# A change to a kernel

A Trainium2 kernel in raw Bass. Each change is traced through the code before it is run; then its result is given, and at the end why.

## The inputs

From the reference program:

~~~python
D_MODEL = 2048
BATCH = 1
SEQ = 256
DEPTH = 2
DEC_BATCH = 8
DEC_SEQ = 1
PAST_LEN = 256
PAGE_SIZE = 128
HS = 64
D_A = D_MODEL // 2
H_A = D_A // HS
R_W = 64
R_A = 64
R_V = 32
GN_EPS = 64e-5
HD = 64
D_B = D_MODEL // 2
H_B = D_B // HD
G_KV = 4
R_Q = H_B // G_KV
KV_W = G_KV * HD
CMP_LEN = 32
CMP_STRIDE = 16
CMP_HID = 128
SEL_LEN = 64
N_TOP = 16
WIN = 512
Q_BLOCK = 32
NUM_BUCKETS = 32
MAX_DIST = 128
SCALE = HD ** -0.5
A_COLS = 4 * D_A + R_W + R_A
B_COLS = 2 * D_B + 6 * KV_W + 3 * H_B
IN_COLS = A_COLS + B_COLS + 2 * D_MODEL
ALPHA = (2 * DEPTH) ** 0.25
BETA = (8 * DEPTH) ** -0.25
LN_EPS = 1e-5
NEG = -1e30
kernel_name = 'hybrid_rwkv7_nsa_decoder_step'
~~~

The reference program's inputs, by name, type and shape:

~~~text
x_prompt: float32 [1, 256, 2048]
x_sample: float32 [8, 1, 2048]
cache_kv: float32 [2, 20, 128, 4, 4, 64]
cache_win_kv: float32 [2, 8, 256, 2, 4, 64]
state_wkv: float32 [2, 8, 16, 64, 64]
state_shift: float32 [2, 8, 4224]
page_table: int32 [8, 2]
w_in: float32 [2, 2048, 11952]
mu_shift: float32 [2, 4224]
rw_w0: float32 [2, 1024]
rw_w2: float32 [2, 64, 1024]
rw_a0: float32 [2, 1024]
rw_a2: float32 [2, 64, 1024]
rw_kk: float32 [2, 1024]
rw_ka: float32 [2, 1024]
rw_rk: float32 [2, 16, 64]
rw_gn_g: float32 [2, 1024]
rw_gn_b: float32 [2, 1024]
rw_v0: float32 [1, 1024]
rw_v1: float32 [1, 1024, 32]
rw_v2: float32 [1, 32, 1024]
cmp_w1: float32 [2, 2, 2048, 128]
cmp_b1: float32 [2, 2, 128]
cmp_w2: float32 [2, 2, 128, 64]
cmp_b2: float32 [2, 2, 64]
rel_bias: float32 [32, 16]
w_up_a: float32 [2, 1024, 2048]
w_up_b: float32 [2, 1024, 2048]
w_out: float32 [2, 2048, 2048]
ln_g: float32 [2, 2048]
ln_b: float32 [2, 2048]
~~~

## The kernel

This version passes the check below. Parts that the changes do not touch are left out, as marked.

~~~python
import math
from contextlib import ExitStack
import numpy as np
import concourse.bass as bass
from concourse import mybir
F32 = mybir.dt.float32
I32 = mybir.dt.int32
ALU = mybir.AluOpType
ACT = mybir.ActivationFunctionType
AX = mybir.AxisListType
P = 128
D = 2048
KT = D // P
SEQ, NB = 256, 8
T = SEQ + NB
DEPTH = 2
HD = 64
NG, NH = 4, 16
R0, K0, V0, LO, Z0 = 0, 8, 16, 24, 25
Q0, KV0, GL, ZB0 = 33, 41, 53, 54
A_TILES = 33
H_TILES = 62
C = 64
NCH = SEQ // C
NPAIR = 8
LEVELS = 5
NBLK = 15
NSQ = NB + 1
KEYS = SEQ + 1
A_COLS = 4224
GL_COL = 6784
TAIL_COL = GL_COL + 48
NEG = -1e30
ALPHA = (2 * DEPTH) ** 0.25
LN_EPS, GN_EPS = 1e-5, 64e-5
DECAY = -math.exp(-0.5)
SCALE = HD ** -0.5
MU, PW0, PA0, PKK, PKA, PRK, PGG, PGB, PV0 = 0, 33, 41, 49, 57, 65, 73, 81, 89
LNG, LNB, CB1, B2K = 97, 113, 129, 131
N_PAR = 132
OM, W0H, A0H, V0H, KA1 = 0, 33, 41, 49, 57
N_DER = 65
IDENT, ONES, BLOCK, STRICT, INCL, LV0 = 0, 1, 2, 3, 4, 5
N_MATS = 11
SEL_W = 98 + P
SELT_C = N_MATS * P + SEQ + 2 + SEL_W
MASK_C = SELT_C + 2 * P
N_CONST = MASK_C + NB * NB
TILES = ([("lo", LO)] + [("v", V0 + i) for i in range(8)] + [("k", K0 + i) for i in range(8)] + [("r", R0 + i) for i in range(8)]
         + [("z", Z0 + i) for i in range(8)] + [("kv", KV0 + i) for i in range(12)] + [("gl", GL)] + [("q", Q0 + i) for i in range(8)]
         + [("zb", ZB0 + i) for i in range(8)] + [("ga", i) for i in range(16)] + [("gb", i) for i in range(16)]
         + [("up", i) for i in range(16)] + [("out", i) for i in range(16)])
N_TILES = len(TILES)
FIRST = {}
for number, (kind, _) in enumerate(TILES):
    FIRST.setdefault(kind, number)
BEHIND = {"low": 12, "bon": 6, "a1": 4, "tok": 10, "x2": 3}
# ... lines 58 to 61 left out
def plan():
    upto = {}
    for L in range(DEPTH):
        first = L * N_TILES * KT
        m = upto[L, "start"] = first + (FIRST["r"] + 1) * KT
        m = upto[L, "ss"] = m + 10
        m = upto[L, "bc"] = m + 10
        for hp in range(NPAIR):
            m = upto[L, hp, "need"] = max(m, first + (FIRST["r"] + hp + 1) * KT)
            for name, n in BEHIND.items():
                m = upto[L, hp, name] = min(m + n, first + FIRST["ga"] * KT)
        upto[L, "mixers"] = first + FIRST["ga"] * KT
        upto[L, "gates"] = first + FIRST["up"] * KT
        upto[L, "up"] = first + FIRST["out"] * KT
        upto[L, "out"] = first + N_TILES * KT
    return upto
UPTO = plan()
def bucket(d):
    if d < 16:
        return max(d, 0)
    return min(31, 16 + int(math.log(d / 16) / math.log(8) * 16 + 1e-9))
def constants():
# ... lines 84 to 91 left out
    scan = np.tile((np.arange(SEQ) % C != 0)[None], (P, 1))
# ... lines 93 to 95 left out
    mask = np.tile(np.eye(NB).reshape(1, NB * NB), (P, 1))
    parts = mats + [scan, rows, sel, selt, mask]
    return np.concatenate([np.asarray(m, np.float32) for m in parts], 1)
class Steps:
    def __init__(self, sem, rounds):
        self.sem, self.value, self.passed, self.names = sem, {}, [0], []
        for it, names in enumerate(rounds):
            for name in names.split():
                self.names.append((it, name))
                self.value[it, name] = len(self.names)
            self.passed.append(len(self.names))
        self.k = 0
    def done(self, ins, it, name):
        assert self.names[self.k] == (it, name), ((it, name), self.names[self.k])
        self.k += 1
        ins.then_inc(self.sem, 1)
def hybrid_trunk(nc, ins, outs):
    (x_t, w_all, par, sht, lora, v2w, v1, b2v, toep, bs, states, c_cmp, c_sel, c_win, w1d, w2d, page_table, c_mats, pick) = ins
    (y_t, kv_t, win_old, wkv_prompt, shift_t, wkv_sample) = outs
    n_phys = c_cmp.shape[1]
    with ExitStack() as ctx:
        def sb(name, shape, dt=F32):
            return ctx.enter_context(nc.sbuf_tensor(name, shape, dt))
        def sem(name):
            return ctx.enter_context(nc.semaphore(name))
        XT = sb("XT", [P, KT, T])
        H = sb("H", [P, H_TILES, T])
        WT = sb("WT", [P, 2, KT, P])
        CM = sb("CM", [P, N_CONST])
        PICK = sb("PICK", [48, 48])
        TOEP = sb("TOEP", [P, NH, 2 * P])
        BS = sb("BS", [NH, KEYS + NBLK])
        PT = sb("PT", [P, DEPTH, N_PAR])
        PD = sb("PD", [P, DEPTH, N_DER])
        SHT = sb("SHT", [P, DEPTH, A_TILES, NB])
        SHO = sb("SHO", [P, A_TILES, NB + 1])
        VF = sb("VF", [P, 8, T])
        VT = sb("VT", [P, 3, 4 * P])
        GT = sb("GT", [P, 2, 48])
        GS = sb("GS", [NH, 3, NB])
        KCT = sb("KCT", [P, 2, NSQ * NBLK])
        KNVC = sb("KNVC", [P, NSQ * 4 * HD])
        KN = KNVC[:, 0:8 * T].rearrange("p (t n) -> p t n", n=T)
        VC = KNVC[0:NBLK, :].rearrange("p (s n) -> p s n", n=4 * HD)
# ... lines 140 to 143 left out
        PAGES = sb("PAGES", [1, 2 * NB], I32)
        ARENA_N = 11860
        ARENA = sb("ARENA", [P, ARENA_N])
        used = [0]
        def fresh():
            used[0] = 0
        def take(rows, *shape):
            n = int(np.prod(shape))
            a = ARENA[0:rows, used[0]:used[0] + n]
            used[0] += n
            assert used[0] <= ARENA_N, used
            if len(shape) == 2:
                a = a.rearrange("p (a b) -> p a b", b=shape[1])
            if len(shape) == 3:
                a = a.rearrange("p (a b c) -> p a b c", b=shape[1], c=shape[2])
            return a
        PB = ctx.enter_context(nc.psum_tensor("PB", [P, 8, 512], F32))
        def cm(i, n=1):
            return CM[:, i * P:(i + n) * P]
        SCAN = CM[:, N_MATS * P:N_MATS * P + SEQ]
        ROWOK = CM[:, N_MATS * P + SEQ:N_MATS * P + SEQ + 1]
        ident = cm(IDENT)
        def to_row(k):
            at = SELT_C - SEL_W + 98 - (32 * (k % 4) + 2 * (k // 4))
            return CM[:, at:at + P]
        def from_row(k):
            j, v = k % 4, k // 4
            return slice(32 * j, 32 * j + 32), CM[32 * j:32 * j + 32, SELT_C + v * P:SELT_C + v * P + P]
        MASK = CM[0:NH, MASK_C:MASK_C + NB * NB].rearrange("p (b n) -> p b n", n=NB)
        fresh()
        TLO, VV1, SQ = take(P, T), take(32, T), take(P, 8, T)
        RN = take(P, T)
        used[0] -= 9 * T
        TH, XX = ARENA[:, used[0]:used[0] + 3 * T].rearrange("p (a b) -> p a b", b=T), take(P, 8, P)
        LW, AV, CS = take(P, T), take(P, 2, T), take(P, SEQ)
        GP, GI = take(P, NCH, C + 1), take(P, SEQ)
        TMP, BB, KP, RK, VS = (take(P, T) for _ in range(5))
        KF = RK
        AR = take(P, NCH, 2, C)
        BT, KTT, BC, KC = (take(P, SEQ) for _ in range(4))
        LT, RB, AK, RKK, YY = (take(P, 4, P) for _ in range(5))
        LM = take(P, 4, P)
        TOK = take(P, 3, 2, P)
        RS, US = take(P, 2, C), take(P, 2, C)
        ST = take(P, 2, P)
        SV = take(P, 6, C)
        fresh()
        S4, M4 = take(P, C, C), take(P, C, C)
        VEC, SA, YS, YS2 = take(P, 6, C), take(P, C), take(P, C), take(C, P)
        fresh()
        SQG, TZ, GNR = take(P, 8, T), take(P, 8, T), take(P, T)
        fresh()
        CTX = take(P, NSQ, NG, P)
        W1D, W2 = take(P, 16, P), take(P, HD)
        HX, HY, HT = take(P, 2, 270), take(P, 2, 270), take(P, 2, 270)
        SG = take(48, T)
        fresh()
        QS, KD, KCD, VG, VCG = take(P, 2, T), take(P, 2, SEQ), take(P, 16), take(P, 4, HD), take(NBLK, HD)
        SS, SC, NM, RSM, RR, CG = take(P, 2, 3 * P), take(P, 2, 16), take(P, 2, 3), take(P, 2, 3), take(P, 2, 3), take(P, 2, 3)
        PTS, PCT = take(P, 2, 3 * P), take(NBLK, SEQ)
        SVB, SVW = take(P, 4, 256), take(P, 4, 256)
        KTS, QALL, QBD = take(P, 4, 2, KEYS), take(P, 32, NB), take(P, 2, NH)
        SAS, SCS, VCB, KCB = take(NH, 2, KEYS), take(NH, 16), take(NBLK, 256), take(P, 2, NBLK)
        NMS, RSS, RRS, CGS = take(NH, 3), take(NH, 3), take(NH, 3), take(NH, 3)
        SNEW = take(NH, 2, NB)
        PTT, PNT, PCC, OALL = take(P, 64), take(NB, 32), take(NBLK, NH), take(P, 32, NB)
        fresh()
        LSQ, LST = take(P, KT, T), take(P, T)
        d_const, d_par, d_toep, d_lora, d_w1, d_page = (sem(n) for n in (
            "const_loaded", "params_loaded", "bias_loaded", "lora_loaded", "cmp_loaded", "pages_loaded"))
        d_state, d_pt = (sem(n) for n in ("states_loaded", "page_table_loaded"))
        d_x = [sem(f"x_loaded{q}") for q in range(4)]
        d_att = [sem("att_loaded0"), sem("att_loaded1")]
        st_shift, st_kv, st_wkv, st_swkv, st_win, st_y = (sem(n) for n in (
            "shift_stored", "kv_stored", "wkv_stored", "sample_wkv_stored", "window_copied", "y_stored"))
        w_in_slot = [[sem(f"weights_in_slot{s}{h}") for h in "ab"] for s in range(2)]
        tile_done = [sem("tile_done0"), sem("tile_done1")]
        tile_out = [sem("tile_out0"), sem("tile_out1")]
        scaled = sem("tile_scaled")
        S = {}
        def steps(phase, rounds, **engines):
            for e, names in engines.items():
                S[phase + "_" + e] = Steps(sem(phase + "_" + e), [names(i) if callable(names) else names for i in range(rounds)])
        lv = range(1, LEVELS + 1)
        ch = range(NCH)
        steps("par", 1, v="om half ka")
# ... lines 230 to 235 left out
        steps("mix", DEPTH, a="tanh v gates pick", t="v0 v1 v2 v3 gates pick", v="gate")
        steps("mixv", DEPTH, a="v0 v1 v2")
        steps("rs", DEPTH, t="vec y", v="vec m1 sa w m2 s1 m3 s2 m4 y y2 out")
        steps("gn", DEPTH, t="mu mu2 var bc bc2", v="yc yc2 eps rs yn yn2 aff bon sz out", a="sq sq2 sqrt tanh")
# ... lines 240 to 246 left out
        steps("zb", DEPTH, a="tanh", v="sz out")
        steps("up", DEPTH * 16, v="a b")
        steps("xa", DEPTH, a="scale")
        steps("ln", DEPTH, t="mu var", v="yc eps rs yn aff", a="sq sqrt")
        def on(eng, key, it, name):
            eng.wait_ge(S[key].sem, S[key].value[it, name])
        def before(eng, key, it):
            if S[key].passed[it]:
                eng.wait_ge(S[key].sem, S[key].passed[it])
        def mark(key, it, ins, name):
            S[key].done(ins, it, name)
        def projected(eng, L, kind, i=0):
            n = L * N_TILES + FIRST[kind] + i
            eng.wait_ge(tile_out[n % 2], n // 2 + 1)
        def all_projected(eng, L, kind, i):
            n = L * N_TILES + FIRST[kind] + i
            eng.wait_ge(tile_out[n % 2], n // 2 + 1)
            eng.wait_ge(tile_out[1 - n % 2], (n - 1) // 2 + 1)
        def a_tile(L, kind, t):
            return VF[:, t - V0, :] if kind == "v" and L == 0 else H[:, t, :]
        block = ctx.enter_context(nc.Block())
        @block.sync
        def _(sp):
            for q in range(4):
                sp.dma_start(XT[:, 4 * q:4 * q + 4, :], x_t[:, 4 * q:4 * q + 4, :]).then_inc(d_x[q], 16)
            for n in range(DEPTH * N_TILES):
                L, i = divmod(n, N_TILES)
                s, u = n % 2, n // 2
                if u:
                    sp.wait_ge(tile_done[s], u)
                for half in range(2):
                    sp.dma_start(WT[:, s, 8 * half:8 * half + 8, :], w_all[L, i, :, 8 * half:8 * half + 8, :]).then_inc(w_in_slot[s][half], 16)
        @block.gpsimd
        def _(po):
            def dma(out, in_, s):
                po.dma_start(out, in_).then_inc(s, 16)
# ... lines 283 to 292 left out
            dma(TOEP[:, :, :], toep, d_toep)
            po.wait_ge(d_pt, 16)
            for L in range(DEPTH):
                dma(win_old[L], c_win[L], st_win)
# ... lines 297 to 309 left out
                on(po, "rw_a", (L + 1) * NPAIR - 1, f"o{NCH - 1}")
                po.wait_ge(st_wkv, (L + 1) * NPAIR * 32)
                dma(S4[:, :, :], states[L], d_state)
                on(po, "rs_v", L, "s2")
                dma(wkv_sample[L], S4[:, :, :], st_swkv)
                on(po, "gn_v", L, "out")
                for kd in range(2):
                    ik = L * 2 + kd
                    if kd:
                        on(po, "cm_t", ik - 1, "out")
                    dma(W1D[:, :, :], w1d[L, kd], d_w1)
                    dma(W2[:, :], w2d[L, kd], d_w1)
# ... lines 322 to 325 left out
                on(po, "cm_v", L * 2 + 1, "out")
# ... lines 327 to 337 left out
            dma(y_t, XT[:, :, :], st_y)
            po.wait_ge(st_y, 16)
            po.wait_ge(st_shift, DEPTH * 16)
            po.wait_ge(st_kv, DEPTH * 16)
            po.wait_ge(st_win, DEPTH * 16)
            po.wait_ge(st_wkv, DEPTH * NPAIR * 32)
            po.wait_ge(st_swkv, DEPTH * 16)
        @block.tensor
        def _(pe):
            mm, tr = nc.tensor.matmul, nc.tensor.transpose
            at = [0]
            def transpose(out, in_):
                return tr(out, in_, ident[0:in_.shape[0], 0:in_.shape[0]])
            def project(*place):
                while at[0] < UPTO[place]:
                    n, k = divmod(at[0], KT)
                    L, i = divmod(n, N_TILES)
                    kind, t = TILES[i]
                    s, u = n % 2, n // 2
                    if k == 0:
                        pe.wait_ge(w_in_slot[s][0], 16 * (u + 1))
                        if u:
                            pe.wait_ge(tile_out[s], u)
                        if kind == "lo" and L:
                            on(pe, "ln_v", L - 1, "aff")
                        if kind == "out" and t < 2:
                            all_projected(pe, L, "up", 15)
                    if n == 0 and k % 4 == 0:
                        pe.wait_ge(d_x[k // 4], 16)
                    if k == 8:
                        pe.wait_ge(w_in_slot[s][1], 16 * (u + 1))
                    m, bank, start, stop = P, 6 + s, k == 0, k == KT - 1
                    if kind == "up":
                        x = H[:, (Z0 if k < 8 else ZB0 - 8) + k, :]
                        bank, start, stop = (6 if k < 8 else 4) + s, k % 8 == 0, k % 8 == 7
                    elif kind == "out":
                        x = H[:, k, :]
                    else:
                        x = XT[:, k, :]
                        m = 48 if kind == "gl" else P
                    ins = mm(PB[0:m, bank, 0:T], WT[:, s, k, 0:m], x, start=start, stop=stop)
                    if k == KT - 1:
                        ins.then_inc(tile_done[s], 1)
                    at[0] += 1
            for L in range(DEPTH):
# ... lines 383 to 409 left out
                    def wait(*pairs):
                        for key, name in pairs:
                            on(pe, key, it, name)
# ... lines 413 to 505 left out
                for n, t in enumerate((6, 7, 10, 11)):
# ... lines 507 to 513 left out
                on(pe, "mix_v", L, "gate")
# ... lines 515 to 520 left out
                for q in range(6):
                    ins = transpose(PB[0:C, q // 4, (q % 4) * P:(q % 4) * P + P], SV[:, q, :])
                mark("rs_t", L, ins, "vec")
                on(pe, "rs_v", L, "y2")
                on(pe, "mix_a", L, "v")
# ... lines 526 to 531 left out
                on(pe, "gn_v", L, "yc")
# ... lines 533 to 535 left out
                on(pe, "gn_a", L, "sq")
# ... lines 537 to 541 left out
                on(pe, "gn_v", L, "rs")
# ... lines 543 to 546 left out
                on(pe, "gn_v", L, "yn")
# ... lines 548 to 551 left out
                on(pe, "gn_v", L, "yn2")
                for kd in range(2):
                    ik = L * 2 + kd
                    on(pe, "cm_a", ik, "ctx")
                    pe.wait_ge(d_w1, (ik + 1) * 32)
                    pe.wait_ge(d_page, (ik + 1) * NB * 32)
                    for s in range(16):
                        for gp in range(2):
# ... lines 560 to 562 left out
                    on(pe, "cm_v", ik, "g")
                    hx = HX.rearrange("p a (s g n) -> p a s g n", g=2, n=NBLK)
# ... lines 565 to 574 left out
                for g2 in range(2):
                    it = L * 2 + g2
                    for e in range(2):
                        for j in range(4):
# ... lines 579 to 595 left out
                            on(pe, "ap_v", it, f"ps{e}{j}")
# ... lines 597 to 602 left out
                            on(pe, "ap_a", it, f"pt{e}{j}")
# ... lines 604 to 611 left out
                before(pe, "ap_v", L * 2 + 2)
                for b in range(NB):
# ... lines 614 to 625 left out
                    on(pe, "as_v", it, "ps")
# ... lines 627 to 632 left out
                    on(pe, "as_a", it, "pt")
# ... lines 634 to 643 left out
                on(pe, "zb_v", L, "out")
# ... lines 645 to 657 left out
        def _(sc):
            act = nc.scalar.activation
            at = [0]
            def copy(out, in_):
                return act(out, in_, ACT.Copy)
            def take_out(*place):
                while (at[0] + 1) * KT <= UPTO[place]:
                    n = at[0]
                    L, i = divmod(n, N_TILES)
                    kind, t = TILES[i]
                    s, u = n % 2, n // 2
                    at[0] += 1
                    if kind in ("up", "out"):
                        continue
                    sc.wait_ge(tile_done[s], u + 1)
                    psum = PB[:, 6 + s, 0:T]
                    if kind in ("lo", "v", "k", "r", "z"):
                        if kind == "lo" and L == 0:
                            on(sc, "par_v", 0, "om")
                        act(a_tile(L, kind, t), psum, ACT.Copy, scale=PD[:, L, OM + t:OM + t + 1]).then_inc(scaled, 1)
                    elif kind in ("kv", "q", "zb"):
                        copy(H[:, t, :], psum).then_inc(tile_out[s], 1)
                    elif kind == "gl":
                        copy(H[0:48, t, :], PB[0:48, 6 + s, 0:T]).then_inc(tile_out[s], 1)
                    else:
                        if kind == "gb" and t == 0:
                            sc.wait_ge(st_kv, 16 * (L + 1))
                        act(H[:, t if kind == "ga" else Q0 + t, :], psum, ACT.Tanh, scale=0.5).then_inc(tile_out[s], 1)
            for L in range(DEPTH):
# ... lines 687 to 701 left out
                    def wait(*pairs):
                        for key, name in pairs:
                            on(sc, key, it, name)
# ... lines 705 to 756 left out
                if L:
                    before(sc, "as_t", L * NB)
                for n in range(4):
# ... lines 760 to 762 left out
                    if n < 3:
                        mark("mixv_a", L, ins, f"v{n}")
                mark("mix_a", L, ins, "v")
# ... lines 766 to 769 left out
                sc.wait_ge(st_swkv, (L + 1) * 16)
# ... lines 771 to 774 left out
                on(sc, "gn_v", L, "eps")
                mark("gn_a", L, act(GNR[:, :], GNR[:, :], ACT.Sqrt), "sqrt")
                mark("gn_a", L, act(TZ[:, :, :], H[:, Z0:Z0 + 8, :], ACT.Tanh, scale=0.5), "tanh")
                on(sc, "gn_v", L, "out")
                for kd in range(2):
                    ik = L * 2 + kd
                    if kd:
                        on(sc, "cm_t", ik - 1, "out")
                    for g in range(NG):
                        tile = H[(g % 2) * HD:(g % 2) * HD + HD, KV0 + 2 * kd + g // 2, 0:SEQ].rearrange("p (n two) -> p two n", two=2)
                        for par in range(2):
                            ins = copy(CTX[par * HD:par * HD + HD, NB, g, :], tile[:, par, :])
                    mark("cm_a", ik, ins, "ctx")
                    on(sc, "cm_v", ik, "x4")
                    mark("cm_a", ik, act(HT[:, :, :], HY[:, :, :], ACT.Tanh, scale=0.7978845608028654), "th")
                for g2 in range(2):
                    it = L * 2 + g2
                    for e in range(2):
# ... lines 793 to 807 left out
                        for j in range(4):
# ... lines 809 to 816 left out
                            on(sc, "ap_t", it, f"pt{e}{j}")
                            mark("ap_a", it, copy(PTS[:, :, :], PB[:, 3:5, 0:3 * P]), f"pt{e}{j}")
                for b in range(NB):
# ... lines 820 to 826 left out
                    on(sc, "as_t", it, "pt")
# ... lines 828 to 830 left out
                on(sc, "as_v", (L + 1) * NB - 1, "o")
# ... lines 832 to 842 left out
        def _(ve):
            tt, ts, stt = nc.vector.tensor_tensor, nc.vector.tensor_scalar, nc.vector.scalar_tensor_tensor
            cp, red, recip = nc.vector.tensor_copy, nc.vector.tensor_reduce, nc.vector.reciprocal
            at, mixed = [0], [0]
            def spread(a, *shape):
                return a.broadcast_to(list(shape))
            def mix(*place):
                while (at[0] + 1) * KT <= UPTO[place]:
                    n = at[0]
# ... lines 852 to 869 left out
            for L in range(DEPTH):
                def own(key, name):
                    on(ve, key, L, name)
# ... lines 873 to 892 left out
                for hp in range(NPAIR):
                    it = L * NPAIR + hp
                    def wait(*names):
                        for n in names:
                            key, name = n if isinstance(n, tuple) else ("rw_v", n)
                            on(ve, key, it, name)
                    def v(name, ins):
                        mark("rw_v", it, ins, name)
                    def par(col):
                        return PT[:, L, col + hp:col + hp + 1]
# ... lines 903 to 946 left out
                    def masked(out, bank, x, m):
                        for q in range(2):
                            src = PB[:, bank + q, :].rearrange("p (a c x n) -> p x a c n", a=2, x=2, n=C)[:, x]
                            ins = tt(o4(out[:, 2 * q:2 * q + 2]), src, spread(m4(m), P, 2, 2, C), ALU.mult)
                        return ins
# ... lines 952 to 980 left out
                    if it:
                        ve.wait_ge(st_wkv, it * 32)
                    v("st", nc.vector.memset(ST[:, :, :], 0.0))
                    for c in ch:
# ... lines 985 to 1001 left out
                across = lambda q: spread(VEC[:, q:q + 1, :], P, C, C)
                down = lambda x: spread(x.unsqueeze(2), P, C, C)
                s4, m4_ = S4[:, :, :], M4[:, :, :]
                ve.wait_ge(d_state, (L + 1) * 16)
                own("rs_v", "vec")
                mark("rs_v", L, tt(m4_, s4, across(4), ALU.mult), "m1")
                own("rs_v", "m1")
                mark("rs_v", L, red(SA[:, :], m4_, AX.X, ALU.add), "sa")
                mark("rs_v", L, tt(s4, s4, across(1), ALU.mult), "w")
                own("rs_v", "w")
                mark("rs_v", L, tt(m4_, down(SA[:, :]), across(5), ALU.mult), "m2")
                own("rs_v", "m2")
                mark("rs_v", L, tt(s4, s4, m4_, ALU.subtract), "s1")
                own("rs_v", "s1")
                mark("rs_v", L, tt(m4_, down(VEC[:, 3, :]), across(2), ALU.mult), "m3")
                own("rs_v", "m3")
                mark("rs_v", L, tt(s4, s4, m4_, ALU.add), "s2")
                own("rs_v", "s2")
                mark("rs_v", L, tt(m4_, s4, across(0), ALU.mult), "m4")
                own("rs_v", "m4")
                mark("rs_v", L, red(YS[:, :], m4_, AX.X, ALU.add), "y")
                own("rs_v", "y")
# ... lines 1024 to 1055 left out
                    def wait2(*pairs):
                        for key, name in pairs:
                            on(ve, key, ik, name)
# ... lines 1059 to 1080 left out
                    def wait3(*pairs):
                        for key, name in pairs:
                            on(ve, key, it, name)
# ... lines 1084 to 1134 left out
                    def wait4(*pairs):
                        for key, name in pairs:
                            on(ve, key, it, name)
# ... lines 1138 to 1179 left out
                for i in range(16):
# ... lines 1181 to 1183 left out
                    ga, gb = H[:, i, :], H[:, Q0 + i, :]
                    ve.wait_ge(tile_done[s], u + 1)
                    if i == 0:
                        all_projected(ve, L, "gb", 15)
                    mark("up_v", it, stt(ga, ga, 1.0, PB[:, 6 + s, 0:T], ALU.add, ALU.mult), "a")
                    mark("up_v", it, stt(gb, gb, 1.0, PB[:, 4 + s, 0:T], ALU.add, ALU.mult), "b")
                    on(ve, "up_v", it, "b")
                    tt(ga, ga, gb, ALU.add).then_inc(tile_out[s], 1)
                own("xa_a", "scale")
                for i in range(16):
                    n = L * N_TILES + FIRST["out"] + i
                    s, u = n % 2, n // 2
                    x = XT[:, i, :]
                    ve.wait_ge(tile_done[s], u + 1)
                    stt(x, PB[:, 6 + s, 0:T], 0.5, x, ALU.mult, ALU.add).then_inc(tile_out[s], 1)
                own("ln_t", "mu")
                mark("ln_v", L, stt(XT[:, :, :], spread(PB[:, 0:1, 0:T], P, KT, T), -1.0 / D, XT[:, :, :], ALU.mult, ALU.add), "yc")
# ... lines 1201 to 1219 left out
    for n, (kind, t) in enumerate(TILES):
# ... lines 1221 to 1238 left out
    v0 = np.broadcast_to(i["rw_v0"], (DEPTH, 8 * P))
# ... lines 1240 to 1273 left out
    pick = np.zeros((48, 3, 16), f)
# ... lines 1275 to 1294 left out
OUTPUTS = [(P, KT, T), (DEPTH, P, 12, T), (DEPTH, NB, P, 4, 256), (DEPTH, NPAIR, P, C), (DEPTH, P, A_TILES, NB + 1),
           (DEPTH, P, C, C)]
def kernel(**inputs):
# ... lines 1298 to 1301 left out
    arrays, ins, outs = {}, [], []
    for name, a in packed({k: _np.asarray(v) for k, v in inputs.items()}).items():
        arrays[f"in_{name}"] = a
        ins.append(nc.dram_tensor(f"in_{name}", a.shape, mybir.dt.from_np(a.dtype), kind="ExternalInput").ap())
    for i, shape in enumerate(OUTPUTS):
        outs.append(nc.dram_tensor(f"out_{i}", shape, F32, kind="ExternalOutput").ap())
# ... lines 1308 to 1311 left out
~~~

## The check

Each version is built for the chip and then run in the instruction-level simulator with its race detector on. The run must end, and the outputs must be finite and agree with the reference within bounds. A version can fail by a data race, a semaphore race, a deadlock, NaN or inf, wrong values, a read of memory that it has not written, or a refusal by the build. The simulator fills memory that was never written with NaN and refuses most reads of bytes that still belong to an earlier tile.

## Change 1, to the kernel above

~~~diff
--- before.py
+++ after.py
@@ -48,17 +48,24 @@
 N_CONST = MASK_C + NB * NB
 TILES = ([("lo", LO)] + [("v", V0 + i) for i in range(8)] + [("k", K0 + i) for i in range(8)] + [("r", R0 + i) for i in range(8)]
          + [("z", Z0 + i) for i in range(8)] + [("kv", KV0 + i) for i in range(12)] + [("gl", GL)] + [("q", Q0 + i) for i in range(8)]
-         + [("zb", ZB0 + i) for i in range(8)] + [("ga", i) for i in range(16)] + [("gb", i) for i in range(16)]
+         + [("zb", ZB0 + i) for i in range(8)] + [("gb", i) for i in range(16)] + [("ga", i) for i in range(16)]
          + [("up", i) for i in range(16)] + [("out", i) for i in range(16)])
 N_TILES = len(TILES)
 FIRST = {}
 for number, (kind, _) in enumerate(TILES):
     FIRST.setdefault(kind, number)
+GB_AT = [*range(V0, V0 + 9), KV0 + 6, KV0 + 7, KV0 + 10, KV0 + 11, GL, KV0, KV0 + 1]
 BEHIND = {"low": 12, "bon": 6, "a1": 4, "tok": 10, "x2": 3}
 BEHIND.update({f"y{j}": 2 for j in range(1, LEVELS + 1)})
 BEHIND.update({f"z{j}": 4 for j in range(1, LEVELS + 1)})
 for chunk in range(NCH):
     BEHIND.update({f"r{chunk}": 2, f"u{chunk}": 2, f"s{chunk}": 3})
+BEHIND_MIX = {"v0": 5, "v1": 5, "v2": 5, "v3": 5, "vec": 110, "mu": 4, "mu2": 5, "sq": 0, "var": 16, "gbc": 5, "bc2": 26,
+              "h0": 12, "out0": 48, "h1": 12, "out1": 0}
+for head in range(NH):
+    BEHIND_MIX.update({f"sc{head}": 6, f"pt{head}": 3, f"o{head}": 2})
+for sample in range(NB):
+    BEHIND_MIX.update({f"sc_s{sample}": 4, f"pt_s{sample}": 2, f"o_s{sample}": 2})
 def plan():
     upto = {}
     for L in range(DEPTH):
@@ -69,8 +76,10 @@
         for hp in range(NPAIR):
             m = upto[L, hp, "need"] = max(m, first + (FIRST["r"] + hp + 1) * KT)
             for name, n in BEHIND.items():
-                m = upto[L, hp, name] = min(m + n, first + FIRST["ga"] * KT)
-        upto[L, "mixers"] = first + FIRST["ga"] * KT
+                m = upto[L, hp, name] = min(m + n, first + FIRST["gb"] * KT)
+        m = upto[L, "mixers"] = first + FIRST["gb"] * KT
+        for name, n in BEHIND_MIX.items():
+            m = upto[L, name] = min(m + n, first + FIRST["up"] * KT)
         upto[L, "gates"] = first + FIRST["up"] * KT
         upto[L, "up"] = first + FIRST["out"] * KT
         upto[L, "out"] = first + N_TILES * KT
@@ -188,15 +197,14 @@
         ST = take(P, 2, P)
         SV = take(P, 6, C)
         fresh()
-        S4, M4 = take(P, C, C), take(P, C, C)
+        S4, M4 = take(P, C, C), take(P, C // 2, C)
         VEC, SA, YS, YS2 = take(P, 6, C), take(P, C), take(P, C), take(C, P)
+        CTX = take(P, NSQ, NG, P)
+        W2, SG = take(P, HD), take(48, T)
         fresh()
-        SQG, TZ, GNR = take(P, 8, T), take(P, 8, T), take(P, T)
-        fresh()
-        CTX = take(P, NSQ, NG, P)
-        W1D, W2 = take(P, 16, P), take(P, HD)
+        TZ, W1D, SQG, GNR = take(P, 8, T), take(P, 16, P), take(P, 8, T), take(P, T)
+        used[0] -= 9 * T
         HX, HY, HT = take(P, 2, 270), take(P, 2, 270), take(P, 2, 270)
-        SG = take(48, T)
         fresh()
         QS, KD, KCD, VG, VCG = take(P, 2, T), take(P, 2, SEQ), take(P, 16), take(P, 4, HD), take(NBLK, HD)
         SS, SC, NM, RSM, RR, CG = take(P, 2, 3 * P), take(P, 2, 16), take(P, 2, 3), take(P, 2, 3), take(P, 2, 3), take(P, 2, 3)
@@ -211,7 +219,8 @@
         LSQ, LST = take(P, KT, T), take(P, T)
         d_const, d_par, d_toep, d_lora, d_w1, d_page = (sem(n) for n in (
             "const_loaded", "params_loaded", "bias_loaded", "lora_loaded", "cmp_loaded", "pages_loaded"))
-        d_state, d_pt = (sem(n) for n in ("states_loaded", "page_table_loaded"))
+        d_state = [sem("states_loaded0"), sem("states_loaded1")]
+        d_pt, d_w2 = sem("page_table_loaded"), sem("cmp_out_loaded")
         d_x = [sem(f"x_loaded{q}") for q in range(4)]
         d_att = [sem("att_loaded0"), sem("att_loaded1")]
         st_shift, st_kv, st_wkv, st_swkv, st_win, st_y = (sem(n) for n in (
@@ -233,10 +242,10 @@
               a="th exp sv tok x2 " + " ".join(f"y{j}" for j in lv) + " " + " ".join(f"r{c} u{c} o{c}" for c in ch),
               v=lambda it: ("lw one gate cum " + ("vd vg vm " if it >= NPAIR else "") + "kb kf kp rk at rt bt kt bc kc bon lt rb ak rkk x0 x1 lm1 "
                             + " ".join(f"lm{j + 1} z{j}" for j in range(1, LEVELS)) + f" z{LEVELS} st " + " ".join(f"s{c}" for c in ch)))
-        steps("mix", DEPTH, a="tanh v gates pick", t="v0 v1 v2 v3 gates pick", v="gate")
-        steps("mixv", DEPTH, a="v0 v1 v2")
-        steps("rs", DEPTH, t="vec y", v="vec m1 sa w m2 s1 m3 s2 m4 y y2 out")
-        steps("gn", DEPTH, t="mu mu2 var bc bc2", v="yc yc2 eps rs yn yn2 aff bon sz out", a="sq sq2 sqrt tanh")
+        steps("mix", DEPTH, a="tanh gates pick", t="v0 v1 v2 v3 gates pick", v="gate")
+        steps("mixv", DEPTH, a="v0 v1 v2 v3")
+        steps("rs", DEPTH, t="vec y", v="vec " + " ".join(f"m1{h} sa{h} w{h} m2{h} s1{h} m3{h} s2{h} m4{h} y{h}" for h in range(2)) + " y2 out")
+        steps("gn", DEPTH, t="mu mu2 var bc bc2", v="yc yc2 eps rs yn yn2 aff bon sz out", a="sq sq2 tanh sqrt")
         steps("cm", DEPTH * 2, a="ctx th", t="h out", v="x x2 x3 x4 g out")
         steps("ap", DEPTH * 2, a=" ".join(f"stg{e} " + " ".join(f"exp{e}{j} pt{e}{j}" for j in range(4)) for e in range(2)),
               t=" ".join(f"sc{e}{j} pt{e}{j} o{e}{j}" for e in range(2) for j in range(4)),
@@ -309,20 +318,27 @@
                 before(po, "rw_t", (L + 1) * NPAIR)
                 on(po, "rw_a", (L + 1) * NPAIR - 1, f"o{NCH - 1}")
                 po.wait_ge(st_wkv, (L + 1) * NPAIR * 32)
-                dma(S4[:, :, :], states[L], d_state)
-                on(po, "rs_v", L, "s2")
-                dma(wkv_sample[L], S4[:, :, :], st_swkv)
-                on(po, "gn_v", L, "out")
-                for kd in range(2):
-                    ik = L * 2 + kd
-                    if kd:
-                        on(po, "cm_t", ik - 1, "out")
-                    dma(W1D[:, :, :], w1d[L, kd], d_w1)
-                    dma(W2[:, :], w2d[L, kd], d_w1)
+                halves = [slice(h * C // 2, (h + 1) * C // 2) for h in range(2)]
+                for h, i in enumerate(halves):
+                    dma(S4[:, i, :], states[L, :, i, :], d_state[h])
+                def load_pages(kd):
                     for b in range(NB):
                         for pg in range(2):
                             page = po.value_load(PAGES[0:1, b * 2 + pg:b * 2 + pg + 1], min_val=0, max_val=n_phys - 1)
                             dma(CTX[:, b, :, pg * HD:pg * HD + HD], c_cmp[L, page, kd], d_page)
+                dma(W2[:, :], w2d[L, 0], d_w2)
+                load_pages(0)
+                for h, i in enumerate(halves):
+                    on(po, "rs_v", L, f"s2{h}")
+                    dma(wkv_sample[L, :, i, :], S4[:, i, :], st_swkv)
+                on(po, "rs_v", L, "out")
+                po.wait_ge(st_swkv, (L + 1) * 32)
+                dma(W1D[:, :, :], w1d[L, 0], d_w1)
+                on(po, "cm_t", L * 2, "h")
+                dma(W1D[:, :, :], w1d[L, 1], d_w1)
+                load_pages(1)
+                on(po, "cm_t", L * 2, "out")
+                dma(W2[:, :], w2d[L, 1], d_w2)
                 on(po, "cm_v", L * 2 + 1, "out")
                 for b in range(NB):
                     it = L * NB + b
@@ -341,7 +357,7 @@
             po.wait_ge(st_kv, DEPTH * 16)
             po.wait_ge(st_win, DEPTH * 16)
             po.wait_ge(st_wkv, DEPTH * NPAIR * 32)
-            po.wait_ge(st_swkv, DEPTH * 16)
+            po.wait_ge(st_swkv, DEPTH * 32)
         @block.tensor
         def _(pe):
             mm, tr = nc.tensor.matmul, nc.tensor.transpose
@@ -511,6 +527,7 @@
                         transpose(PB[:, 2, q * P:q * P + P], H[:, KV0 + t, q * P:q * P + P])
                     ins = transpose(PB[0:NB, 2, SEQ:SEQ + P], H[:, KV0 + t, SEQ:T])
                     mark("mix_t", L, ins, f"v{n}")
+                    project(L, f"v{n}")
                 on(pe, "mix_v", L, "gate")
                 for t in range(2):
                     ins = transpose(PB[:, 4, t * 48:t * 48 + 48], SG[:, t * P:t * P + P])
@@ -521,46 +538,54 @@
                 for q in range(6):
                     ins = transpose(PB[0:C, q // 4, (q % 4) * P:(q % 4) * P + P], SV[:, q, :])
                 mark("rs_t", L, ins, "vec")
+                project(L, "vec")
                 on(pe, "rs_v", L, "y2")
-                on(pe, "mix_a", L, "v")
+                on(pe, "mixv_a", L, "v3")
                 mark("rs_t", L, transpose(PB[:, 2, 0:C], YS2[:, :]), "y")
                 on(pe, "mix_a", L, "pick")
                 on(pe, "rs_v", L, "out")
                 for k in range(6):
                     ins = mm(PB[:, k, 0:T], cm(BLOCK), H[:, R0 + k, :], start=True, stop=True)
                 mark("gn_t", L, ins, "mu")
+                project(L, "mu")
                 on(pe, "gn_v", L, "yc")
                 for k in range(6, 8):
                     ins = mm(PB[:, k - 6, 0:T], cm(BLOCK), H[:, R0 + k, :], start=True, stop=True)
                 mark("gn_t", L, ins, "mu2")
+                project(L, "mu2")
                 on(pe, "gn_a", L, "sq")
                 for k in range(8):
                     if k == 6:
                         on(pe, "gn_a", L, "sq2")
                     ins = mm(PB[:, 2, 0:T], to_row(k), SQG[:, k, :], start=k == 0, stop=k == 7)
                 mark("gn_t", L, ins, "var")
+                project(L, "var")
                 on(pe, "gn_v", L, "rs")
                 for k in range(6):
                     rows, sel = from_row(k)
                     ins = mm(PB[:, k, 0:T], sel, GNR[rows, :], start=True, stop=True)
                 mark("gn_t", L, ins, "bc")
+                project(L, "gbc")
                 on(pe, "gn_v", L, "yn")
                 for k in range(6, 8):
                     rows, sel = from_row(k)
                     ins = mm(PB[:, k - 6, 0:T], sel, GNR[rows, :], start=True, stop=True)
                 mark("gn_t", L, ins, "bc2")
+                project(L, "bc2")
                 on(pe, "gn_v", L, "yn2")
                 for kd in range(2):
                     ik = L * 2 + kd
                     on(pe, "cm_a", ik, "ctx")
-                    pe.wait_ge(d_w1, (ik + 1) * 32)
+                    pe.wait_ge(d_w1, (ik + 1) * 16)
                     pe.wait_ge(d_page, (ik + 1) * NB * 32)
                     for s in range(16):
                         for gp in range(2):
                             ins = mm(PB[:, gp, 0:2 * NSQ * NBLK], W1D[:, s, :],
                                      CTX[:, :, 2 * gp:2 * gp + 2, s:s + 8 * (NBLK - 1) + 1:8], start=s == 0, stop=s == 15)
                     mark("cm_t", ik, ins, "h")
+                    project(L, f"h{kd}")
                     on(pe, "cm_v", ik, "g")
+                    pe.wait_ge(d_w2, (ik + 1) * 16)
                     hx = HX.rearrange("p a (s g n) -> p a s g n", g=2, n=NBLK)
                     if kd == 0:
                         for g in range(NG):
@@ -572,6 +597,7 @@
                                 ins = mm(PB[0:NBLK, 1 + s // 2, (s % 2) * 256 + g * HD:(s % 2) * 256 + g * HD + HD],
                                          hx[:, g // 2, s, g % 2, :], W2[:, :], start=True, stop=True)
                     mark("cm_t", ik, ins, "out")
+                    project(L, f"out{kd}")
                 for g2 in range(2):
                     it = L * 2 + g2
                     for e in range(2):
@@ -593,6 +619,8 @@
                                 ins = mm(PB[:, 2, t * 16:t * 16 + NBLK], QS[rj, j // 2, t * P:t * P + P], KCD[rj, 0:NBLK],
                                          start=True, stop=True)
                             mark("ap_t", it, ins, f"sc{e}{j}")
+                            head = g2 * 8 + e * 4 + j
+                            project(L, f"sc{head}")
                             on(pe, "ap_v", it, f"ps{e}{j}")
                             for br in range(2):
                                 for q in range(3):
@@ -600,6 +628,7 @@
                             for t in range(2):
                                 ins = transpose(PB[0:NBLK, 2, 256 + t * P:256 + t * P + P], SC[:, t, 0:NBLK])
                             mark("ap_t", it, ins, f"pt{e}{j}")
+                            project(L, f"pt{head}")
                             on(pe, "ap_a", it, f"pt{e}{j}")
                             on(pe, "ap_v", it, f"pt{e}{j}")
                             o = PB[rj, 5, 0:SEQ]
@@ -609,6 +638,7 @@
                                 mm(o, VG[:, 2 * br, :], PTS[:, br, 0:SEQ], start=br == 0, stop=False)
                                 mm(PB[rj, 5, P:SEQ], VG[:, 2 * br + 1, :], PTS[:, br, SEQ:3 * P], start=False, stop=False)
                             mark("ap_t", it, mm(o, VCG[:, :], PCT[:, :], start=False, stop=True), f"o{e}{j}")
+                            project(L, f"o{head}")
                 before(pe, "ap_v", L * 2 + 2)
                 for b in range(NB):
                     it = L * NB + b
@@ -623,6 +653,7 @@
                     for t in range(2):
                         ins = mm(PB[0:NH, 2, 0:NBLK], QBD[:, t, :], KCB[:, t, :], start=t == 0, stop=t == 1)
                     mark("as_t", it, ins, "sc")
+                    project(L, f"sc_s{b}")
                     on(pe, "as_v", it, "ps")
                     for br in range(2):
                         for pg in range(2):
@@ -630,6 +661,7 @@
                         transpose(PB[0:NB, 3, 64 + br * NH:64 + br * NH + NH], SNEW[:, br, :])
                     ins = transpose(PB[0:NBLK, 3, 96:96 + NH], SCS[:, 0:NBLK])
                     mark("as_t", it, ins, "pt")
+                    project(L, f"pt_s{b}")
                     on(pe, "as_a", it, "pt")
                     for t in range(2):
                         o = PB[:, 4, t * NH:t * NH + NH]
@@ -641,6 +673,7 @@
                             mm(o, VT[0:NB, 2, (2 * br + t) * P:(2 * br + t) * P + P], PNT[:, br * NH:br * NH + NH], start=False, stop=False)
                         ins = mm(o, VCB[:, t * P:t * P + P], PCC[:, :], start=False, stop=True)
                     mark("as_t", it, ins, "o")
+                    project(L, f"o_s{b}")
                 on(pe, "zb_v", L, "out")
                 on(pe, "gn_v", L, "out")
                 project(L, "gates")
@@ -680,9 +713,12 @@
                     elif kind == "gl":
                         copy(H[0:48, t, :], PB[0:48, 6 + s, 0:T]).then_inc(tile_out[s], 1)
                     else:
-                        if kind == "gb" and t == 0:
+                        if kind == "gb" and t == 9:
+                            on(sc, "mix_t", L, "v3")
                             sc.wait_ge(st_kv, 16 * (L + 1))
-                        act(H[:, t if kind == "ga" else Q0 + t, :], psum, ACT.Tanh, scale=0.5).then_inc(tile_out[s], 1)
+                        if kind == "ga" and t == 0:
+                            on(sc, "gn_v", L, "out")
+                        act(H[:, t if kind == "ga" else GB_AT[t], :], psum, ACT.Tanh, scale=0.5).then_inc(tile_out[s], 1)
             for L in range(DEPTH):
                 if L:
                     sc.wait_ge(st_shift, 16 * L)
@@ -754,39 +790,48 @@
                 before(sc, "rw_t", (L + 1) * NPAIR)
                 before(sc, "rw_v", (L + 1) * NPAIR)
                 mark("mix_a", L, act(SG[:, :], H[0:48, GL, :], ACT.Tanh, scale=0.5), "tanh")
+                def stage_rows(kd):
+                    for g in range(NG):
+                        tile = H[(g % 2) * HD:(g % 2) * HD + HD, KV0 + 2 * kd + g // 2, 0:SEQ].rearrange("p (n two) -> p two n", two=2)
+                        for par in range(2):
+                            ins = copy(CTX[par * HD:par * HD + HD, NB, g, :], tile[:, par, :])
+                    mark("cm_a", L * 2 + kd, ins, "ctx")
+                stage_rows(0)
                 if L:
                     before(sc, "as_t", L * NB)
                 for n in range(4):
                     on(sc, "mix_t", L, f"v{n}")
                     copy(VT[:, 0:2, n * P:n * P + P], PB[:, 2, 0:SEQ].rearrange("p (t n) -> p t n", n=P))
                     ins = copy(VT[0:NB, 2, n * P:n * P + P], PB[0:NB, 2, SEQ:SEQ + P])
-                    if n < 3:
-                        mark("mixv_a", L, ins, f"v{n}")
-                mark("mix_a", L, ins, "v")
+                    mark("mixv_a", L, ins, f"v{n}")
+                    take_out(L, f"v{n}")
                 on(sc, "mix_t", L, "gates")
                 mark("mix_a", L, copy(GT.rearrange("p a b -> p (a b)"), PB[:, 4, 0:96]), "gates")
                 on(sc, "mix_t", L, "pick")
                 mark("mix_a", L, copy(GS.rearrange("p a b -> p (a b)"), PB[0:NH, 5, 0:24]), "pick")
-                sc.wait_ge(st_swkv, (L + 1) * 16)
+                take_out(L, "vec")
+                take_out(L, "mu")
                 on(sc, "gn_v", L, "yc")
                 mark("gn_a", L, act(SQG[:, 0:6, :], H[:, 0:6, :], ACT.Square), "sq")
                 on(sc, "gn_v", L, "yc2")
                 mark("gn_a", L, act(SQG[:, 6:8, :], H[:, 6:8, :], ACT.Square), "sq2")
+                take_out(L, "mu2")
+                sc.wait_ge(st_swkv, (L + 1) * 32)
+                mark("gn_a", L, act(TZ[:, :, :], H[:, Z0:Z0 + 8, :], ACT.Tanh, scale=0.5), "tanh")
                 on(sc, "gn_v", L, "eps")
                 mark("gn_a", L, act(GNR[:, :], GNR[:, :], ACT.Sqrt), "sqrt")
-                mark("gn_a", L, act(TZ[:, :, :], H[:, Z0:Z0 + 8, :], ACT.Tanh, scale=0.5), "tanh")
+                for name in ("var", "gbc", "bc2"):
+                    take_out(L, name)
                 on(sc, "gn_v", L, "out")
                 for kd in range(2):
                     ik = L * 2 + kd
                     if kd:
-                        on(sc, "cm_t", ik - 1, "out")
-                    for g in range(NG):
-                        tile = H[(g % 2) * HD:(g % 2) * HD + HD, KV0 + 2 * kd + g // 2, 0:SEQ].rearrange("p (n two) -> p two n", two=2)
-                        for par in range(2):
-                            ins = copy(CTX[par * HD:par * HD + HD, NB, g, :], tile[:, par, :])
-                    mark("cm_a", ik, ins, "ctx")
+                        on(sc, "cm_t", ik - 1, "h")
+                        stage_rows(1)
                     on(sc, "cm_v", ik, "x4")
                     mark("cm_a", ik, act(HT[:, :, :], HY[:, :, :], ACT.Tanh, scale=0.7978845608028654), "th")
+                    take_out(L, f"h{kd}")
+                    take_out(L, f"out{kd}")
                 for g2 in range(2):
                     it = L * 2 + g2
                     for e in range(2):
@@ -814,8 +859,12 @@
                                     ins = act(SS[:, br, w], SS[:, br, w], ACT.Exp, bias=NM[:, t, br + 1:br + 2],
                                               accum_out=RSM[:, t, br + 1:br + 2])
                             mark("ap_a", it, ins, f"exp{e}{j}")
+                            head = g2 * 8 + e * 4 + j
+                            take_out(L, f"sc{head}")
                             on(sc, "ap_t", it, f"pt{e}{j}")
                             mark("ap_a", it, copy(PTS[:, :, :], PB[:, 3:5, 0:3 * P]), f"pt{e}{j}")
+                            take_out(L, f"pt{head}")
+                            take_out(L, f"o{head}")
                 for b in range(NB):
                     it = L * NB + b
                     on(sc, "as_v", it, "max")
@@ -824,10 +873,13 @@
                         ins = act(SAS[:, br, :], SAS[:, br, :], ACT.Exp, bias=NMS[:, br + 1:br + 2],
                                   accum_out=RSS[:, br + 1:br + 2])
                     mark("as_a", it, ins, "exp")
+                    take_out(L, f"sc_s{b}")
                     on(sc, "as_t", it, "pt")
                     copy(PTT[:, :], PB[:, 3, 0:64])
                     copy(PNT[:, :], PB[0:NB, 3, 64:96])
                     mark("as_a", it, copy(PCC[:, :], PB[0:NBLK, 3, 96:96 + NH]), "pt")
+                    take_out(L, f"pt_s{b}")
+                    take_out(L, f"o_s{b}")
                 on(sc, "as_v", (L + 1) * NB - 1, "o")
                 mark("zb_a", L, act(TZ[:, :, :], H[:, ZB0:ZB0 + 8, :], ACT.Tanh, scale=0.5), "tanh")
                 on(sc, "zb_v", L, "out")
@@ -999,28 +1051,30 @@
                     cp(VEC[a * C:a * C + C, 0:4, :], PB[0:C, 0, :].rearrange("p (q n) -> p q n", n=P)[:, :, a * C:a * C + C])
                     ins = cp(VEC[a * C:a * C + C, 4:6, :], PB[0:C, 1, 0:2 * P].rearrange("p (q n) -> p q n", n=P)[:, :, a * C:a * C + C])
                 mark("rs_v", L, ins, "vec")
-                across = lambda q: spread(VEC[:, q:q + 1, :], P, C, C)
-                down = lambda x: spread(x.unsqueeze(2), P, C, C)
-                s4, m4_ = S4[:, :, :], M4[:, :, :]
-                ve.wait_ge(d_state, (L + 1) * 16)
                 own("rs_v", "vec")
-                mark("rs_v", L, tt(m4_, s4, across(4), ALU.mult), "m1")
-                own("rs_v", "m1")
-                mark("rs_v", L, red(SA[:, :], m4_, AX.X, ALU.add), "sa")
-                mark("rs_v", L, tt(s4, s4, across(1), ALU.mult), "w")
-                own("rs_v", "w")
-                mark("rs_v", L, tt(m4_, down(SA[:, :]), across(5), ALU.mult), "m2")
-                own("rs_v", "m2")
-                mark("rs_v", L, tt(s4, s4, m4_, ALU.subtract), "s1")
-                own("rs_v", "s1")
-                mark("rs_v", L, tt(m4_, down(VEC[:, 3, :]), across(2), ALU.mult), "m3")
-                own("rs_v", "m3")
-                mark("rs_v", L, tt(s4, s4, m4_, ALU.add), "s2")
-                own("rs_v", "s2")
-                mark("rs_v", L, tt(m4_, s4, across(0), ALU.mult), "m4")
-                own("rs_v", "m4")
-                mark("rs_v", L, red(YS[:, :], m4_, AX.X, ALU.add), "y")
-                own("rs_v", "y")
+                for h in range(2):
+                    i = slice(h * C // 2, (h + 1) * C // 2)
+                    s4, m4_ = S4[:, i, :], M4[:, :, :]
+                    across = lambda q: spread(VEC[:, q:q + 1, :], P, C // 2, C)
+                    down = lambda x: spread(x[:, i].unsqueeze(2), P, C // 2, C)
+                    ve.wait_ge(d_state[h], (L + 1) * 16)
+                    mark("rs_v", L, tt(m4_, s4, across(4), ALU.mult), f"m1{h}")
+                    own("rs_v", f"m1{h}")
+                    mark("rs_v", L, red(SA[:, i], m4_, AX.X, ALU.add), f"sa{h}")
+                    mark("rs_v", L, tt(s4, s4, across(1), ALU.mult), f"w{h}")
+                    own("rs_v", f"w{h}")
+                    mark("rs_v", L, tt(m4_, down(SA), across(5), ALU.mult), f"m2{h}")
+                    own("rs_v", f"m2{h}")
+                    mark("rs_v", L, tt(s4, s4, m4_, ALU.subtract), f"s1{h}")
+                    own("rs_v", f"s1{h}")
+                    mark("rs_v", L, tt(m4_, down(VEC[:, 3, :]), across(2), ALU.mult), f"m3{h}")
+                    own("rs_v", f"m3{h}")
+                    mark("rs_v", L, tt(s4, s4, m4_, ALU.add), f"s2{h}")
+                    own("rs_v", f"s2{h}")
+                    mark("rs_v", L, tt(m4_, s4, across(0), ALU.mult), f"m4{h}")
+                    own("rs_v", f"m4{h}")
+                    mark("rs_v", L, red(YS[:, i], m4_, AX.X, ALU.add), f"y{h}")
+                    own("rs_v", f"y{h}")
                 cp(YS2[:, 0:C], YS[0:C, :])
                 mark("rs_v", L, cp(YS2[:, C:P], YS[C:P, :]), "y2")
                 own("rs_t", "y")
@@ -1181,10 +1235,10 @@
                     n = L * N_TILES + FIRST["up"] + i
                     s, u = n % 2, n // 2
                     it = L * 16 + i
-                    ga, gb = H[:, i, :], H[:, Q0 + i, :]
+                    ga, gb = H[:, i, :], H[:, GB_AT[i], :]
                     ve.wait_ge(tile_done[s], u + 1)
                     if i == 0:
-                        all_projected(ve, L, "gb", 15)
+                        all_projected(ve, L, "ga", 15)
                     mark("up_v", it, stt(ga, ga, 1.0, PB[:, 6 + s, 0:T], ALU.add, ALU.mult), "a")
                     mark("up_v", it, stt(gb, gb, 1.0, PB[:, 4 + s, 0:T], ALU.add, ALU.mult), "b")
                     on(ve, "up_v", it, "b")
~~~

### Trace

1. Hunks in order.
 - `TILES` puts `gb` before `ga`. `GB_AT` gives new `H` rows for `gb`. `BEHIND_MIX` spreads 512 gate matmuls (banks 6, 7) over the mixers.
 - `plan`: `mixers` now ends at `FIRST["gb"]`, with new keys per place.
 - Arena: `M4` is halved. `CTX`, `W2`, `SG` move behind `YS2`. `TZ, W1D, SQG, GNR` share a region, with `HX, HY, HT` over `SQG`.
 - Semaphores: `d_state` becomes two, `d_w2` is new, `st_swkv` counts 32 per layer.
 - Steps: `mixv` gains v3, `mix_a` loses v, `rs_v` is doubled by halves, and `gn_a` swaps tanh and sqrt.
 - GpSimd queue: state halves, `W2` and `load_pages(0)` are issued early.
 - PE: `project` after most mixer steps, `d_w1` at 16 per kd, and a `d_w2` wait.
 - ScalarE: `stage_rows`, `take_out` calls, and new waits for gb 9 and ga 0.
 - VectorE: the state update in two halves; the `up` loop reads `GB_AT`.

2. Tile order and `GB_AT`. The list is 16..24, 47, 48, 51, 52, 53, 41, 42, which is 16 entries. gb 9 writes row 47, and `on(sc, "mix_t", L, "v3")` with `st_kv` stands before it; v3 covers the transposes of rows 47, 48, 51, 52. Row 53 (`GL`) is read by the `SG` tanh earlier on ScalarE. Rows 41 and 42 are read by `stage_rows(0)`, also earlier on ScalarE, ahead of the copies that pace PE's v0..v3, so ScalarE's wait for v3 covers both reads. Rows 16..24 are V and LO. Their printed consumers finish in the head-pair loop, which ScalarE awaits by `before(sc, "rw_v", ...)`. A reader in the left-out `gn` lines cannot be excluded, and nothing is concluded from it.

3. Does the gate schedule deadlock? Relative to `FIRST["gb"] * KT` = 62·16 = 992, the places are: v3 20, vec 130, mu 134, mu2 139, var 155, gbc 160, bc2 186, h0 198, out0 246, h1 258. Each head adds 11, giving 434 after head 15. Each sample adds 8, giving 498. `gates` is 512.
 - First trips: PE starts tile 1 at 16, inside v3's 20, and needs no gb tile taken out.
 - Middle: inside `vec`, PE starts tile 8 at 128 and needs tile 6 taken out. ScalarE's `take_out(L, "vec")` takes tiles 1..7 after gates and pick, both marked by PE earlier.
 - Tile 9 starts inside `var`; tile 7 is already out. Tile 9 is taken at gbc, when v3 is long past.
 - ga 0 ends at 272, first reached at `sc1` (275). ScalarE has already passed its wait on `gn_v` "out".
 - Last: after o_s7 at 498, `gates` completes the 512.
 No cycle appears in these counts.

4. State halves. `s4` has 32 rows and `M4` is [P, 32, 64]; `spread(..., P, C // 2, C)` fits. For h=1, `m11` overwrites `M4` after `own("rs_v", "y0")`. `s20` releases the first store, and later VectorE work only reads that half. The names `m10 sa0 w0 m20 s10 m30 s20 m40 y0` come in marking order. `m4_` reads precede its overwrites by waits. This closes.

5. Arena extents, new mixer layout, in fp32 elements: `S4` 0..4096, `M4` ..6144, `VEC` ..6528, `SA` ..6592, `YS` ..6656, `YS2` ..6784, `CTX` (9·4·128 = 4608) 6784..11392, `W2` ..11456, `SG` ..11720. The limit of 11860 holds. The second region: `TZ` 0..2112, `W1D` ..4160, `SQG` ..6272, `GNR` ..6536, then `HX, HY, HT` 4160..5780. `W1D` overlaps `S4` and 64 elements of `M4`. Its DMA waits for `rs_v` "out" and `st_swkv` (L+1)·32, so both are finished. `TZ` is written after the same `st_swkv` wait.

6. What of the head-pair layout lies under the early `CTX`? `TLO, VV1, SQ, RN` take 11·264 = 2904, and minus 9·264 gives 528. `XX` 1024 → 1552. `LW` 264 → 1816, `AV` 528 → 2344, `CS` → 2600, `GP` 260 → 2860, `GI` → 3116. Five T-wide tiles → 4436. `AR` 512 → 4948. Four of 256 → 5972. Five of 512 → 8532. `LM` → 9044, `TOK` 768 → 9812, `RS` and `US` → 10068, `ST` 256 → 10324, `SV` 6·64 = 384 → 10708.
 `CTX` therefore covers `TOK` partly, `RS`, `US`, `ST` and all of `SV`. The first group is dead or stored by the time the GpSimd queue has passed `before(po, "rw_t", ...)`, the last `rw_a` "o" and `st_wkv`. Is `SV` dead too?

7. `SV` is read after the head pairs: `ins = transpose(PB[0:C, q // 4, ...], SV[:, q, :])` for q 0..5, then `mark("rs_t", L, ins, "vec")`. This belongs to `rs_t`, not to `rw_t`. Sample b of `CTX` starts at 6784 + 512b: b=6 is 9856..10368, b=7 is 10368..10880. Thus the pages for b=6 cover `SV` 10324..10368 and those for b=7 cover 10368..10708, on all 128 partitions. In the former layout `S4, M4` ended at 8192 and `VEC..YS2` at 8832, and `CTX` was loaded only after `gn_v` "out", downstream of "vec".

8. Is there an indirect order? For L=0 the queue issues: waits on `rw_t`, `rw_a` o3 and `st_wkv` 256; two `S4` DMAs; `W2`; then 16 page DMAs. The first later wait is `on(po, "rs_v", L, "s20")`, after `load_pages(0)`. No wait between names `rs_t` or `rs_v`. In the other direction, PE waits on `d_page` only before the "h" matmuls, after the `SV` transposes. PE must first run v0..v3, each paced by ScalarE copies, then `mix_v` "gate", the gates transposes and pick. The `rw` waits all lie before that. So a DMA write of `SV` bytes and the PE read of them have no order either way. The Trainium skill's DMA page says the ordering an author has is the completion semaphore; here the conflicting write waits for nothing that follows the read. This is a race on each layer, whichever comes first in time.

9. Remaining places. `stage_rows(0)` writes `CTX` sample 8 at 10880..11392 and `SG` is at 11456, both beyond `SV`'s end 10708; these close. `W2` for kd=1 waits for `cm_t` "out" of kd=0. `load_pages(1)`, `W1D` kd=1 and `stage_rows(1)` wait for `cm_t` "h". `d_w1` at 16·(ik+1) and `d_w2` at 16·(ik+1) match one DMA each. The `d_state[h]` counts match (L+1)·16. `GNR` (6272..6536) overwrites `VEC` and `SA` only in the norm phase, after `rs_v` "out". New gate outputs use banks 6 and 7, while the printed norm, compression and head matmuls use 0..5. The left-out sample lines cannot be checked.

10. Weighing: no cycle was found in the gate schedule and no space overflow. The certain fault is `load_pages(0)` for samples 6 and 7 landing on `SV` with no wait for `rs_t` "vec". The detector should report this missing order on any schedule, in layer 0, before any output is compared. If timing were unlucky, the values of the sample state step would also be wrong. The forecast is a data race in SBUF.

Verdict before the run: it fails with a data race (chance of passing: 5 in 100).

### Result

The version failed with a data race.

~~~text
RaceCondition: Single-core race (core 0)
WRITE(ARENA) without proper synchronization with prior op READ(ARENA) which is PE instruction #2110, but this WRITE is only synchronized with PE instructions through #2072. The current op is SDMA packets on SWDGE queue 0 (qPoolDynamic) engines 0,1,2,3,4,5,6,7,8,9,10,11,12,13,14,15 (#47 on engine 0).
Prior Instruction I-5171 :  PE Matmult out=[dt.float32@PB_set:[[4096, 64], [1, 128]]] in=[dt.float32@CM_set:[[2212, 128], [1, 128]], dt.float32@ARENA_set+10324:[[11860, 128], [1, 64]]] start_tensor_calc=True stop_tensor_calc=True is_transpose=True tile_size=(128, 64) tile_position=(0, 0) 
Current Instruction I-1056 :  PL DMACopy out=[dt.float32@ARENA_set+9920:[[11860, 128], [128, 4], [1, 64]], R64[Pool_bcreg0_lo:Pool_bcreg0_hi]] in=[dt.float32@in_c_cmp_set:R[Pool_tmp_1054][[64, 512], [1, 1], [1, 64]], R64[Pool_bcreg0_lo:Pool_bcreg0_hi]] queue=qPoolDynamic mode=Copy oob_is_err=True cce_op=AluOpType.bypass single_packet=False ant_dge_precooked=False  update:S[pages_loaded]+=16
~~~

## Trying a fix

Step 7 of the trace found this and step 8 its missing order. Offset 9920 is page half 1 of sample 6, whose last group writes 10304..10368; the read by PE #2110 at 10324 is the q = 0 transpose of `SV`. The pages must wait for `rs_t` "vec".

~~~diff
--- before.py
+++ after.py
@@ -328,4 +328,5 @@
                             dma(CTX[:, b, :, pg * HD:pg * HD + HD], c_cmp[L, page, kd], d_page)
                 dma(W2[:, :], w2d[L, 0], d_w2)
+                on(po, "rs_t", L, "vec")
                 load_pages(0)
                 for h, i in enumerate(halves):
~~~

The mark on "vec" follows all six `SV` transposes, so both samples 6 and 7 are ordered behind them; `W2` at 11392 clears `SV`. The state DMAs stay ahead of the new wait, and nothing PE needs before "vec" is issued behind it in the printed lines, so no cycle is expected. No count or space changes. What remains is a second fault in left-out readers of the moved gate rows or arena tiles. Chance of passing: 86 in 100.

The patched version passed the check.

The run confirms that the `rs_t` "vec" wait cures the fault and closes no cycle, and the left-out readers that the forecast feared raised no error; the patched version was not run on a chip. The wait also holds back the page loads of samples 0 to 5, which end below `SV`, so part of the early loading is given up. A wait inside `load_pages`, before sample 6 when `kd` is 0, would keep it (not run).

## Why change 1 failed

A write into reused arena bytes must be ordered after the last read of what they held before; the rule comes from the message. Here that reader belongs to the `rs` phase, while the waits ahead of the page loads belong to the head pairs.

In the first kernel, page DMAs stood behind `on(po, "gn_v", L, "out")`, and `CTX` occupied 0..4608, clear of `SV`.

A chip could be harmed: engines synchronize only through semaphores, so a page landing early would replace the vectors of the state update. Whether the timing would bring this about was not run.

The trace in hindsight. The forecast before the first run was right, and steps 6 to 8 decided it.

Step 6 is false where it says "`CTX` therefore covers `TOK` partly". `TOK` is 9044..9812, wholly inside 6784..11392, and part of `RB`, all of `AK`, `RKK`, `YY` and `LM` lie there too. The verdict does not change.

The places in step 3 recount correctly: 20, 130, 155, 186, 258, 434 and 498. The race report settled nothing about the later gate schedule; the patched version then ran to the end with that schedule unchanged. Step 2 left readers of rows 16..24 in unprinted lines open, and step 9 did the same for the sample lines; the check of the patched version found no fault there.

To carry over. When a change reassigns arena offsets or issues a load earlier, compute the load's extent against every buffer of the preceding layout, and find for each overlapped buffer an order, direct or through other waits, that puts the load after the last access to the shared bytes, even when that access belongs to a later named phase than the waits already present.
